# A change to a kernel

A Trainium2 kernel in raw Bass. Each change is traced through the code before it is run; then its result is given, and at the end why.

## The inputs

From the reference program:

~~~python
D_MODEL = 1024
BATCH = 1
SEQ = 2048
DEPTH = 1
N_MIXERS = 2
N_SSM_LAYERS = (DEPTH + N_MIXERS - 1) // N_MIXERS
N_ATTN_LAYERS = DEPTH // N_MIXERS
SSM_EXPAND = 2
SSM_D_INNER = SSM_EXPAND * D_MODEL
SSM_HEAD_DIM = 64
SSM_HEADS = SSM_D_INNER // SSM_HEAD_DIM
SSM_STATE = 128
SSM_GROUPS = 8
SSM_HEADS_PER_GROUP = SSM_HEADS // SSM_GROUPS
SSM_CONV = 4
SSM_CHUNK = 256
SSM_CONV_DIM = SSM_D_INNER + 2 * SSM_GROUPS * SSM_STATE
SSM_IN_DIM = SSM_D_INNER + SSM_CONV_DIM + SSM_HEADS
ATTN_HEADS = 16
ATTN_HEAD_DIM = D_MODEL // ATTN_HEADS
MOBA_BLOCK = 256
MOBA_TOPK = 3
Q_BLOCK = 128
N_EXPERTS = 32
N_EXPERT_GROUPS = 4
EXPERTS_PER_GROUP = N_EXPERTS // N_EXPERT_GROUPS
TOP_K = 2
D_EXPERT = 512
DEEPNORM_ALPHA = (2.0 * DEPTH) ** 0.25
DEEPNORM_BETA = (8.0 * DEPTH) ** -0.25
LN_EPS = 1e-5
RMS_EPS = 1e-5
NEG_INF = -1e30
kernel_name = "hybrid_ssd_moba_grouped_moe_deepnorm"
~~~

The reference program's inputs, by name, type and shape:

~~~text
x: float32 [1, 2048, 1024]
c: float32 [1, 1024]
w_ada: float32 [1, 1024, 6144]
b_ada: float32 [1, 6144]
ln_g: float32 [1, 2, 1024]
ln_b: float32 [1, 2, 1024]
ssm_w_in: float32 [1, 1024, 6176]
ssm_conv_w: float32 [1, 4, 4096]
ssm_conv_b: float32 [1, 4096]
ssm_dt_bias: float32 [1, 32]
ssm_a_log: float32 [1, 32]
ssm_d: float32 [1, 32]
ssm_norm_w: float32 [1, 2048]
ssm_w_out: float32 [1, 2048, 1024]
attn_w_qkv: float32 [0, 1024, 3072]
attn_w_o: float32 [0, 1024, 1024]
w_router: float32 [1024, 32]
b_router: float32 [32]
moe_w_gate: float32 [1, 32, 1024, 512]
moe_w_up: float32 [1, 32, 1024, 512]
moe_w_down: float32 [1, 32, 512, 1024]
~~~

## The kernel

This version passes the check below. Parts that the changes do not touch are left out, as marked.

~~~python
from contextlib import ExitStack
from dataclasses import dataclass
import concourse.bass as bass
from concourse import mybir
F32 = mybir.dt.float32
F32R = mybir.dt.float32r
I32 = mybir.dt.int32
ALU = mybir.AluOpType
ACT = mybir.ActivationFunctionType
AX = mybir.AxisListType
P = 128
D = 1024
SEQ = 2048
KK = D // P
TT = SEQ // P
DI = 2048
GROUPS = 8
STATE = 128
HEADS = 32
RH = HEADS // GROUPS
# ... lines 21 to 23 left out
SPANS = SEQ // SPAN
SUBS = SPAN // P
STEPS = GROUPS * SPANS
XBC = DI
COL_B = XBC + DI
COL_C = COL_B + GROUPS * STATE
COL_DT = COL_C + GROUPS * STATE
# ... lines 31 to 45 left out
def in_loop(i, low=0, high=1 << 30):
    return not isinstance(i, int) or low <= i < high
# ... lines 48 to 66 left out
                                base=1 - P, pattern=[[0, P]], channel_multiplier=1).then_inc(k.const_set, 1)
        nc.gpsimd.affine_select(out=k.below[:], in_=k.below[:], compare_op=ALU.is_gt, fill=0.0, base=0,
                                pattern=[[1, P]], channel_multiplier=-1).then_inc(k.const_set, 1)
        nc.gpsimd.tensor_copy(k.tidx[:], k.tidx_i[:]).then_inc(k.const_set, 1)
        nc.gpsimd.tensor_copy(k.tok[:], k.tok_i[:]).then_inc(k.const_set, 1)
        pool.wait_ge(k.const_set, 15)
def clear_semaphores(nc, k):
    with nc.Block() as block:
        @block.gpsimd
        def _(pool):
            for s in k.used:
                pool.sem_clear(s)
def stage(nc, k, build, *args):
    with ExitStack() as semaphores:
        k.used, k.semaphores = [], semaphores
        build(nc, k, *args)
        clear_semaphores(nc, k)
@dataclass
class Tail:
    ymm: tuple
# ... lines 87 to 94 stand in the diff
class Shared:
    pass
def uses(n):
    return sum(SLOT[q] == SLOT[n] for q in range(n + 1))
def earlier_in_slot(n):
    same = [q for q in range(n) if SLOT[q] == SLOT[n]]
    return same[-1] if same else None
def wait_low(eng, o, n):
    if n in BY_POOL:
        eng.wait_ge(o.wo_lo_pool, BY_POOL.index(n) + 1)
    else:
        eng.wait_ge(o.wo_lo, sum(q not in BY_POOL for q in range(n + 1)))
def projection_buffers(k, ctx, first):
    sb, ps, sem = k.makers(ctx)
    o = Shared()
    o.wr = sb("w_router", [P, KK, EXPERTS])
    o.bst, o.mv, o.ve, o.nmr = sb("bst", [P, 2, 6]), sb("mv", [P, 2]), sb("ve", [P, 1]), sb("nmr", [P, 1])
    o.rstd = sb("rstd", [P, 1])
    o.rb = sb("rb", [P, EXPERTS])
    o.mx, o.sm = sb("mx", [P, TT]), sb("sm", [P, TT])
# ... lines 115 to 132 left out
    o.yraw = sb("yraw", [P, YTILES // 2, P])
    wraw[2] = sb("wo_raw2", [P, D])
    pieces(0, 7, 8, 9, 10)
    o.yhi, o.ylo, o.wraw = (yhi0, [halves[1], halves[0]]), (ylo0, [halves[3], halves[2]]), wraw
# ... lines 137 to 144 left out
    (o.wo_scaled, o.wo_hi, o.wo_lo, o.wo_lo_pool, o.y_in, o.hi_done, o.lo_done, o.o_mm, o.adab_in, o.cols_ready,
     o.rows_tr, o.rows_set, o.rows_out) = (sem(n) for n in (
         "wo_scaled wo_hi_done wo_lo_done wo_lo_pool y_in yhi_done ylo_done o_mm adab_in cols_ready "
         "rows_tr rows_set rows_out").split())
    return o
def mixer_steps(nc, k, first):
    with ExitStack() as ctx:
# ... lines 152 to 154 left out
        PIECES = CONV + 2
# ... lines 156 to 164 left out
        with ExitStack() as early:
            lent, _, _ = k.makers(early)
            nv, u, _, _ = (lent(n, [P, GROUPS, SUBS * RH]) for n in "nv u unused0 unused1".split())
            e, row_end = lent("e", [P, GROUPS, SUBS * RH]), lent("row_end", [P, 2, GROUPS, SUBS * RH])
# ... lines 169 to 232 left out
        def of_block(n, b):
            return k.tab[:, n, :].rearrange("p (g n) -> p g n", g=GROUPS)[:, :, SUBS * RH * b:SUBS * RH * (b + 1)]
        def by_group(ap):
            return ap.rearrange("p (g n) -> p g n", g=GROUPS)
        def heads_of(row):
            return row[:].rearrange("p (g r) -> p g r", g=GROUPS).unsqueeze(2).to_broadcast([P, GROUPS, SUBS, RH])
# ... lines 239 to 242 left out
        (w_hi_s, w_lo_s, ac_in, zero_set, zero_out, proj, pj_read, halo, tap, th_done, silu, zmm, zth_done, zs_done,
         xs_tr, b_tr, g_mm, ymm, stmm, yn_tr, xs_out, bs_out, yt_out, diff, seg, ex, gm_done, wt, stm_done, st_done,
         t1_done, y_done, yn_done, sq_done, xdt_done, xend_done, xd_done, y3, gt, ms_done, rs_done) = (
             sem(n) for n in (
                 "w_hi_s w_lo_s ac_in zero_set zero_out proj pj_read halo tap th_done silu zmm zth_done zs_done "
                 "xs_tr b_tr g_mm ymm stmm yn_tr xs_out bs_out yt_out diff seg ex gm_done wt stm_done st_done "
                 "t1_done y_done yn_done sq_done xdt_done xend_done xd_done y3 gt ms_done rs_done").split())
        block = ctx.enter_context(nc.Block())
        w_cols = k.d["w_in"].rearrange("(kk p) n -> p kk n", p=P)
        LAST = STEPS - 1
# ... lines 253 to 260 left out
        def _(sp):
# ... lines 262 to 275 left out
            def rows(i):
# ... lines 277 to 280 left out
                if i >= 1:
                    sp.wait_ge(ymm, SUBS * i)
                sp.dma_start(dec[:].rearrange("p n t -> p (n t)"),
                             k.acd.rearrange("(i n) t -> i (n t)", i=STEPS)[(i % SPANS) * GROUPS + i // SPANS]
                             .partition_broadcast(P)).then_inc(ac_in, 16)
            def store(j, h):
                sp.wait_ge(yt_out, 2 * j + h + 1)
# ... lines 288 to 293 left out
            def clear(g):
                n = MAXT // 2 // GROUPS
                sp.dma_start(k.ysd[(MAXT // 2 + n * g) * P:(MAXT // 2 + n * g + n) * P, :]
                             .rearrange("(p t) (q n) -> p (t q) n", p=P, n=GW),
                             zero[:].unsqueeze(1).to_broadcast([P, n * D // GW, GW])).then_inc(zero_out, 16)
# ... lines 299 to 314 left out
            def load_w(n):
                if n == 0:
                    sp.wait_ge(w_lo_s, PIECES * GROUPS)
# ... lines 318 to 324 left out
            def load_y(i, half):
                if 2 * i + half:
                    sp.wait_ge(o.lo_done, 2 * i + half)
                sp.dma_start(o.yraw[:], k.ytd[i][:, half * KK:(half + 1) * KK, :]).then_inc(o.y_in, 16)
# ... lines 329 to 358 left out
            for i in range(STEPS + 1):
                g, q = i // SPANS, i % SPANS
                if 2 <= i + 1 < STEPS:
                    inputs(i + 1)
                if i == LAST:
# ... lines 364 to 366 left out
                    for h in range(2):
                        sp.wait_ge(y_stored[h], 32 * (STEPS - SPANS + 1))
                    load_y(0, 0)
                if i >= 2:
                    store(i - 2, 1)
                if i == LAST:
                    load_w(3)
                    load_y(0, 1)
                    load_w(4)
                if i < STEPS:
                    if q == 0:
                        if g:
                            piece(PIECES * g + PIECES - 1)
                    if q == 1:
                        clear(g)
                        if g + 1 < GROUPS:
                            for m in range(RAW):
                                piece(PIECES * (g + 1) + m)
                    if q == SPANS - 1 and g + 1 < GROUPS:
                        for m in range(RAW, CONV):
                            piece(PIECES * (g + 1) + m)
                    if i:
                        rows(i)
                    if q == SPANS - 1 and g + 1 < GROUPS:
                        piece(PIECES * (g + 1) + CONV)
# ... lines 392 to 397 stand in the diff
                    ada_load(i)
                if i == LAST:
                    load_w(5)
                    load_y(1, 0)
                    for n in range(6, 11):
                        load_w(n)
            store(LAST, 1)
            sp.wait_ge(zero_out, 16 * GROUPS)
            for h in range(2):
                sp.wait_ge(y_stored[h], 32 * STEPS)
        @block.gpsimd
        def _(pool):
            def products(j, h):
                part = cols(j, 2 * h, 2)
                pool.wait_ge(xs_out, 2 * j + h + 1)
                if j >= 1:
                    pool.wait_ge(ymm, 4 * j + 2 * h - 2)
                nc.gpsimd.tensor_tensor(heads(xdt, h), heads(xw, h),
                                        k.tab[:, 0, part].unsqueeze(2).to_broadcast([P, 2 * RH, HD]), ALU.mult
                                        ).then_inc(xdt_done, 1)
# ... lines 418 to 428 left out
            def gate(j, h):
                x = xw[:, 2 * h:2 * h + 2]
                pool.wait_ge(y_done, 2 * j + h + 1)
# ... lines 432 to 436 left out
            def root(j, h):
                part = slice(2 * h, 2 * h + 2)
                pool.wait_ge(sq_done, 4 * j + 2 * h + 2)
# ... lines 440 to 442 left out
            def low_w(n):
                pool.wait_ge(o.wo_hi, n + 1)
                nc.gpsimd.tensor_tensor(o.w_lo[n][:], o.wraw[SLOT[n]][:], o.w_hi[n][:].bitcast(F32), ALU.subtract
                                        ).then_inc(o.wo_lo_pool, 1)
            nc.gpsimd.memset(zero[:], 0.0).then_inc(zero_set, 1)
            pool.wait_ge(row_out, 16)
            for j in range(STEPS):
# ... lines 450 to 453 left out
                if j == LAST - 1:
                    low_w(0)
                for h in range(2):
                    gate(j, h)
                    root(j, h)
                    if j == LAST - 1 and h == 0:
                        low_w(2)
        @block.tensor
        def _(pe):
            def unit(i, m, half):
                n, b = CONV * i + m, i % 2
                if half == 0:
# ... lines 466 to 474 left out
                for q in range(12 * half, 12 * half + 12):
# ... lines 476 to 478 left out
                if half:
# ... lines 480 to 494 left out
            def turn_x(j, h):
                if h == 0:
                    pe.wait_ge(silu, CONV * (j + 1))
                    if j:
                        pe.wait_ge(yt_out, 2 * j)
# ... lines 500 to 508 left out
            def turn_b(j):
# ... lines 510 to 513 left out
                if j:
                    pe.wait_ge(gm_done, j)
# ... lines 516 to 521 left out
            def sub(j, a):
                n, h, o = SUBS * j + a, a // 2, (a % 2) * GW
                pe.wait_ge(wt, n + 1)
                if a % 2 == 0:
                    pe.wait_ge(xdt_done, 2 * j + h + 1)
                    if 2 * j + h:
                        pe.wait_ge(y_done, 2 * j + h)
# ... lines 529 to 532 left out
                nc.tensor.matmul(yx[:, o:o + GW], cx[j % 2][:, a * P:(a + 1) * P], st[:], start=True, stop=True
                                 ).then_inc(ymm, 1)
# ... lines 535 to 539 left out
            def turn_y(j, h):
# ... lines 541 to 543 left out
                else:
                    pe.wait_ge(yt_out, 2 * j + 1)
# ... lines 546 to 569 left out
            def sums(b):
                pe.wait_ge(chain, LINKS * b + 11)
                if b:
                    pe.wait_ge(gm_done, b)
# ... lines 574 to 582 left out
            def tile0(n):
                if n == 0:
                    pe.wait_ge(pj_read, 2 * CONV * STEPS)
                pe.wait_ge(o.lo_done, 1 + n // KK)
                wait_low(pe, o, n)
                for q, (yp, wp) in enumerate(((o.yhi, o.w_hi), (o.yhi, o.w_lo), (o.ylo, o.w_hi))):
# ... lines 589 to 593 left out
            def turn_rows():
                pe.wait_ge(o.cols_ready, 3)
                pe.wait_ge(zs_done, 2 * STEPS)
# ... lines 597 to 617 left out
            for i in range(1, STEPS):
                j, here = i - 1, i < STEPS
# ... lines 620 to 690 left out
        def _(act):
            def high(n):
# ... lines 693 to 700 left out
                nc.scalar.copy(w_hi[m], raw[n % RAW][:]).then_inc(w_hi_s, 1)
# ... lines 702 to 704 left out
            def out_proj(i, m):
# ... lines 706 to 708 left out
                nc.scalar.copy(ub[:, m, TAPS - 1:], pj[m % 2][:]).then_inc(pj_read, 1)
# ... lines 710 to 714 left out
            def tanh(i, m):
# ... lines 716 to 719 left out
                if m == 1 and i >= 2:
                    act.wait_ge(ymm, SUBS * (i - 1))
# ... lines 722 to 725 left out
            def out_x(j, h):
# ... lines 727 to 729 left out
                nc.scalar.copy(xw[:, 2 * h:2 * h + 2].rearrange("p a n -> p (a n)"), tx[:]).then_inc(xs_out, 1)
            def out_b(j):
# ... lines 732 to 734 left out
                nc.scalar.copy(bs[:].rearrange("p a n -> p (a n)"), tx[:]).then_inc(bs_out, 1)
            def out_y(j, h):
# ... lines 737 to 739 left out
                nc.scalar.copy(yt[h][:].rearrange("p a m t -> p (a m t)"), tx[:]).then_inc(yt_out, 1)
            def squares(j, h):
# ... lines 742 to 744 left out
                for a in range(2 * h, 2 * h + 2):
                    nc.scalar.activation(t1[h][:, a % 2], xw[:, a], ACT.Square, scale=0.5 * GW ** -0.5,
                                         accum_out=ss[:, a:a + 1]).then_inc(sq_done, 1)
# ... lines 748 to 753 left out
            def hm_high(b, first, last):
                for p in range(KK * b + first, KK * b + last):
# ... lines 756 to 765 left out
                    nc.scalar.copy(part(p, 0), xq[p % XR][:]).then_inc(hm_hi, 1)
            def dt_out(b):
# ... lines 768 to 770 left out
                nc.scalar.copy(dts[b % 2][0:2 * HEADS, :], dtP[b][0:2 * HEADS, :]).then_inc(dts_done, 1)
# ... lines 772 to 776 left out
            def powers(b):
# ... lines 778 to 780 left out
                nc.scalar.copy(row_end[:].rearrange("p a g n -> p (a g n)"), gp[:, P:3 * P]).then_inc(row_ready, 1)
# ... lines 782 to 785 left out
            def high_w(n):
                act.wait_ge(o.wo_in[SLOT[n]], 16 * uses(n))
                if n < 1:
                    act.wait_ge(zmm, 2 * LAST)
                elif n < 5:
                    act.wait_ge(proj, CONV * LAST + n)
                elif n < 11:
                    act.wait_ge(zmm, 2 * STEPS)
                elif n == 11:
                    act.wait_ge(tap, 3 * CONV * STEPS)
                elif n == 12:
                    act.wait_ge(ada_done, STEPS)
                elif n == 13:
                    act.wait_ge(silu, CONV * STEPS)
                    act.wait_ge(xs_tr, 2 * STEPS)
                    act.wait_ge(g_mm, STEPS)
                else:
                    act.wait_ge(ymm, SUBS * STEPS)
                w = o.wraw[SLOT[n]]
                if n in BY_POOL:
                    nc.scalar.activation(w[:], w[:], ACT.Copy, scale=k.nwcol[:, n:n + 1]).then_inc(o.wo_scaled, 1)
                    act.wait_ge(o.wo_scaled, BY_POOL.index(n) + 1)
# ... lines 808 to 816 stand in the diff
                act.wait_ge(o.rows_set, 1)
                act.dma_start(k.adad.rearrange("r (q t) -> (r q) t", t=P), o.turned[0:4 * KK, 0:P]).then_inc(o.rows_out, 16)
            act.dma_start(bcol[:], k.d["b_ada_cols"][:, 0:SLICES]).then_inc(bias_in, 16)
            act.dma_start(wdt[:], k.d["w_in"].rearrange("(kk p) n -> p kk n", p=P)[:, :, COL_DT:COL_DT + HEADS]
                          ).then_inc(small_in, 16)
            act.dma_start(k.par[:], k.d["conv_par"]).then_inc(small_in, 16)
            act.dma_start(k.nwcol[:], k.d["norm_w"]).then_inc(small_in, 16)
            act.dma_start(dtb[:], k.d["dt_bias"].partition_broadcast(P)).then_inc(small_in, 16)
            act.dma_start(al[:], k.d["a_log"].partition_broadcast(P)).then_inc(small_in, 16)
            act.dma_start(k.drow[:], k.d["d_skip"].partition_broadcast(P)).then_inc(small_in, 16)
            act.dma_start(k.adab[:], k.d["b_ada_cols"][:, SLICES:]).then_inc(o.adab_in, 16)
            act.wait_ge(c_in, 16)
            nc.scalar.activation(c_tanh[:], csr[:], ACT.Tanh, scale=0.5).then_inc(c_th, 1)
            hm_high(0, 0, 4)
            act.wait_ge(small_in, 16 * 6)
            nc.scalar.copy(wdt_hl[:, :, 0:HEADS], wdt[:]).then_inc(wdt_hi_s, 1)
            nc.scalar.activation(al[:], al[:], ACT.Exp).then_inc(al_done, 1)
            high(0)
            high(1)
            hm_high(0, 4, KK)
            high(2)
# ... lines 838 to 862 left out
            for i in range(1, STEPS + 1):
                j, here = i - 1, i < STEPS
# ... lines 865 to 877 left out
                if i == LAST:
                    high_w(1)
                    high_y(0)
                if i == STEPS:
# ... lines 882 to 894 left out
                if i == STEPS:
# ... lines 896 to 905 left out
                if i == STEPS:
                    high_w(9)
                    high_w(10)
                    high_w(11)
                if here:
                    out_proj(i, 2)
                    next_high(i, 2)
                    tanh(i, 2)
                if i == LAST:
                    high_w(3)
                    high_y(1)
                if i < SPANS:
                    powers(i)
                if j >= 0:
                    squares(j, 0)
                if i == STEPS:
                    high_w(12)
                    high_w(13)
                if here:
                    gates(i, 0)
                if j >= 0:
                    squares(j, 1)
                if here:
# ... lines 929 to 934 stand in the diff
                    out_y(j, 0)
                if here:
# ... lines 937 to 942 stand in the diff
            def low(n):
                dve.wait_ge(w_hi_s, n + 1)
                nc.vector.tensor_tensor(w_lo[n % PIECES], raw[n % RAW][:], w_hi[n % PIECES].bitcast(F32), ALU.subtract
                                        ).then_inc(w_lo_s, 1)
            def next_low(i, m):
                if i % SPANS == SPANS - 1 and i < LAST:
                    low(PIECES * (i // SPANS + 1) + m)
            def edge(i, m):
                if i % SPANS == 0:
                    nc.vector.memset(ub[:, m, 0:TAPS - 1], 0.0).then_inc(halo, 1)
                else:
                    nc.vector.tensor_copy(ub[:, m, 0:TAPS - 1], ub[:, m, SPAN:SPAN + TAPS - 1]).then_inc(halo, 1)
            def conv(i, m):
                n = CONV * i + m
                dve.wait_ge(pj_read, 2 * (n + 1))
                dve.wait_ge(halo, n + 1)
                par = k.par[:, i // SPANS, PAR[m] * (TAPS + 1):(PAR[m] + 1) * (TAPS + 1)]
                for t in range(TAPS - 1):
                    if t:
                        dve.wait_ge(tap, 3 * n + t)
# ... lines 963 to 977 left out
            def segments(i):
                dve.wait_ge(ac_in, 16 * (i + 1))
                nc.vector.tensor_tensor(dec[:], dec[:], k.tab[:, 1, cols(i)].unsqueeze(2)
                                        .to_broadcast([P, SUBS * RH, P]), ALU.subtract).then_inc(diff, 1)
# ... lines 982 to 984 left out
            def masked(j):
                dve.wait_ge(g_mm, j + 1)
                nc.vector.tensor_tensor(gm[:], gp[:].rearrange("p (a t) -> p a t", a=SUBS),
                                        k.mask[:].unsqueeze(1).to_broadcast([P, SUBS, P]), ALU.mult
                                        ).then_inc(gm_done, 1)
                dve.wait_ge(ex, j + 1)
                dve.wait_ge(gm_done, j + 1)
# ... lines 992 to 1002 left out
            def state(n):
# ... lines 1004 to 1007 left out
                else:
                    dve.wait_ge(ymm, n + 1)
                    nc.vector.memset(st[:], 0.0).then_inc(st_done, 1)
            def combine(j, h):
                dve.wait_ge(ymm, SUBS * j + 2 * h + 2)
                if j + 1 < SPANS:
                    dve.wait_ge(ac_mm, j + 2)
                if j:
                    dve.wait_ge(sq_done, 4 * j + 2 * h - 2)
                nc.vector.tensor_tensor(heads(t1[h], 0), yx[:].rearrange("p (n q) -> p n q", q=HD),
                                        k.tab[:, 2, cols(j, 2 * h, 2)].unsqueeze(2).to_broadcast([P, 2 * RH, HD]),
                                        ALU.mult).then_inc(t1_done, 1)
                dve.wait_ge(t1_done, 2 * j + h + 1)
                t = t1[h][:].rearrange("p a n -> p (a n)")
                nc.vector.tensor_tensor(t, t, yi[:], ALU.add).then_inc(y_done, 1)
            def normed(j, h):
                dve.wait_ge(rs_done, 2 * j + h + 1)
                for a in range(2 * h, 2 * h + 2):
                    nc.vector.tensor_scalar(xw[:, a], xw[:, a], rs[:, a:a + 1], None, ALU.mult).then_inc(yn_done, 1)
            def ada(n):
                dve.wait_ge(ada_in, 16 * (n + 1))
                nc.vector.tensor_tensor_reduce(out=wada[:], in0=wada[:], in1=csr[:], scale=1.0, scalar=0.0,
                                               op0=ALU.mult, op1=ALU.add, accum_out=k.ada[:, n:n + 1]
                                               ).then_inc(ada_done, 1)
            def low_w(n):
                dve.wait_ge(o.wo_hi, n + 1)
# ... lines 1034 to 1042 stand in the diff
                dve.wait_ge(ada_done, STEPS)
                for part, one in ((slice(0, KK), 1.0), (slice(KK, 2 * KK), 0.0), (slice(2 * KK, 4 * KK), 1.0)):
                    nc.vector.scalar_tensor_tensor(out=k.ada[:, part], in0=k.ada[:, part], scalar=one,
                                                   in1=k.adab[:, part], op0=ALU.add, op1=ALU.add
                                                   ).then_inc(o.cols_ready, 1)
            count = [0]
            def link(ins):
                count[0] += 1
                ins.then_inc(chain, 1)
                dve.wait_ge(chain, count[0])
            def ada_slice(n):
                dve.wait_ge(slice_in[n % KK], 16 * (n // KK + 1))
                col = n // 2 + KK * (n % 2)
                w = wring[n % KK]
                nc.vector.tensor_tensor_reduce(out=w[:], in0=w[:], in1=csr[:], scale=1.0, scalar=0.0, op0=ALU.mult,
                                               op1=ALU.add, accum_out=mcol[:, col:col + 1]).then_inc(slice_done, 1)
            def hm_full(p):
                kk = p % KK
                dve.wait_ge(x_in[p % XR], 16 * (p // XR + 1))
                x = xq[p % XR]
                nc.vector.tensor_scalar(x[:], x[:], mcol[:, KK + kk:KK + kk + 1], mcol[:, kk:kk + 1], ALU.mult, ALU.add
                                        ).then_inc(full, 1)
            def hm_low(p):
                dve.wait_ge(hm_hi, p + 1)
                nc.vector.tensor_tensor(part(p, 1), xq[p % XR][:], part(p, 0).bitcast(F32), ALU.subtract
# ... lines 1068 to 1078 left out
            def time_steps(b):
                dve.wait_ge(dt_tr, b + 1)
                nc.vector.tensor_tensor(of_block(0, b).rearrange("p g (t r) -> p g t r", t=SUBS),
                                        yx[:, b * P:(b + 1) * P].rearrange("p (t g r) -> p g t r", t=SUBS, g=GROUPS),
# ... lines 1083 to 1108 left out
            def to_end(b):
                dve.wait_ge(row_ready, b + 1)
                link(nc.vector.tensor_tensor(of_block(3, b), end, of_block(1, b), ALU.subtract))
# ... lines 1112 to 1141 left out
            nc.vector.tensor_tensor(wdt_hl[:, :, HEADS:], wdt[:], wdt_hl[:, :, 0:HEADS].bitcast(F32), ALU.subtract
# ... lines 1143 to 1175 left out
            for i in range(1, STEPS):
                j, here = i - 1, i < STEPS
# ... lines 1178 to 1187 left out
                if i == LAST:
                    low_w(1)
# ... lines 1190 to 1207 left out
                if i == LAST:
                    low_y(0)
# ... lines 1210 to 1224 left out
                if i == LAST:
                    low_w(3)
                    low_y(1)
# ... lines 1228 to 1254 left out
            ada_columns()
            low_w(4)
            masked(LAST)
            low_w(5)
            weigh(LAST, 0)
            weigh(LAST, 1)
            low_w(6)
            weigh(LAST, 2)
            weigh(LAST, 3)
            decayed(SUBS * LAST)
            low_w(7)
            state(SUBS * LAST)
            decayed(SUBS * LAST + 1)
            low_w(8)
            state(SUBS * LAST + 1)
            decayed(SUBS * LAST + 2)
            combine(LAST, 0)
            low_w(9)
            state(SUBS * LAST + 2)
            low_w(10)
# ... lines 1275 to 1288 stand in the diff
    HALF = YTILES // 2
    w_hi, w_lo, yraw, yhi, ylo, wraw = o.w_hi, o.w_lo, o.yraw, o.yhi, o.ylo, o.wraw
    r, h2, h2t, wr, rb = o.r, o.h2, o.h2t, o.wr, o.rb
    bst, mv, ve, nmr, rstd, mx, sm, m1, m2 = o.bst, o.mv, o.ve, o.nmr, o.rstd, o.mx, o.sm, o.m1, o.m2
    E, NE = EXPERTS, TT * EXPERTS
    op, tp, cand, lgP = o.op, o.tp, o.cand, o.lgP
    position, total = first
    flat = yraw[:].rearrange("p m t -> p (m t)")
    mixed = h2t[:].rearrange("p q t -> p (q t)")
    y_in, hi_done, lo_done, o_mm = o.y_in, o.hi_done, o.lo_done, o.o_mm
    row_in, mix = sem("row_in"), sem("mix")
    eq = flat[:, 0:NE]
    gs, gh, i1 = (flat[:, (2 * E + n * EGROUPS) * EARLY:(2 * E + (n + 1) * EGROUPS) * EARLY] for n in range(3))
    rb_in, p_ready, exp_done, eq_ready, pos_mm, chain = (sem(n) for n in (
        "rb_in p_ready exp_q eq_ready pos_mm chain_q").split())
    (wr_in, t_done, r_done, bn_done, mv_done, ve_done, rstd_done, nmr_done,
     xn_done, xa_out, ha_done, h2_done, h2_out, tr_done, ht_done, lg_mm, xm_done, xa_done) = (sem(n) for n in (
         "wr_in t_done r_done bn_done mv_done ve_done rstd_done nmr_done "
         "xn_done xa_out ha_done h2_done h2_out trh_done ht_done lg_mm xm_done xa_done").split())
    x_in = sem("xo_in")
    def loop(eng, step, extra=0):
# ... lines 1310 to 1313 left out
            step(2 * h + 1, 1)
        for i in range(TT - 2, TT + extra):
            step(i, i % 2)
    def probs(n):
        return flat[:, 0:n * E] if n == EARLY else flat[:, NE:NE + n * E]
    def others(n):
        return flat[:, n * E:2 * n * E] if n == EARLY else flat[:, NE + n * E:NE + 2 * n * E]
    @block.sync
    def _(sp):
        def load_y(i, half):
            sp.wait_ge(lo_done, 2 * i + half)
            sp.dma_start(yraw[:], k.ytd[bass.ds(i, 1)].rearrange("a p m t -> (a p) m t")
                         [:, half * HALF:(half + 1) * HALF, :]).then_inc(y_in, 16)
        def step(i, b):
            if in_loop(i, 1, TT - 1):
                load_y(i + 1, 0)
            if not in_loop(i, 1):
                sp.wait_ge(*tail.ymm)
                sp.wait_ge(*tail.y_stored[0])
            if in_loop(i, 1):
# ... lines 1334 to 1340 stand in the diff
        sp.dma_start(k.g1[:], k.adad[0].partition_broadcast(P)).then_inc(row_in, 16)
        for row, src, last in ((k.b2, k.adad[1], 12), (k.a1, k.d["ln_g"][0], 13), (k.b1, k.d["ln_b"][0], 14),
                               (k.a2, k.adad[2], 15)):
            wait_low(sp, o, last)
            sp.dma_start(row[:], src.partition_broadcast(P)).then_inc(row_in, 16)
        sp.wait_ge(*tail.y_done)
        sp.dma_start(wr[:], k.d["w_router"].rearrange("(kk p) e -> p kk e", p=P)).then_inc(wr_in, 16)
        sp.dma_start(rb[:], k.d["b_router"].partition_broadcast(P)).then_inc(rb_in, 16)
        loop(sp, step)
    @block.gpsimd
    def _(pool):
        def step(i, b):
            pool.wait_ge(ve_done, i + 1)
            nc.gpsimd.tensor_tensor(rstd[:], ve[:], k.negh[:, 0:1], ALU.pow).then_inc(rstd_done, 1)
            pool.wait_ge(xn_done, i + 1)
            pool.wait_ge(ha_done, i + 1)
            nc.gpsimd.tensor_tensor(r[:], r[:], k.a1[:], ALU.mult).then_inc(xm_done, 1)
            pool.wait_ge(xm_done, i + 1)
            nc.gpsimd.tensor_tensor(r[:], r[:], k.b1[:], ALU.add).then_inc(xa_done, 1)
        loop(pool, step)
    @block.tensor
    def _(pe):
        def products(b, n):
            q = 0
            for yp, wp in ((yhi, w_hi), (yhi, w_lo), (ylo, w_hi)):
# ... lines 1366 to 1370 left out
        def turn(j):
            pe.wait_ge(h2_done, j + 1)
            if in_loop(j, 1):
                pe.wait_ge(ht_done, 2 * j)
            else:
                pe.wait_ge(*tail.y_done)
            for n in range(2):
                for q in range(4):
                    tr = nc.tensor.transpose(tp[n][:, q * P:(q + 1) * P],
                                             h2[:, (4 * n + q) * P:(4 * n + q + 1) * P], k.ident[:])
                tr.then_inc(tr_done, 1)
        def logits(j):
            pe.wait_ge(ht_done, 2 * (j + 1))
            if not in_loop(j, 1):
                pe.wait_ge(wr_in, 16)
            if isinstance(j, int) and j >= EARLY:
                pe.wait_ge(p_ready, 1)
            for kk in range(KK):
                mm = nc.tensor.matmul(lgP[:, bass.ds(j * EXPERTS, EXPERTS)], h2t[:, kk, :], wr[:, kk, :],
                                      start=kk == 0, stop=kk == KK - 1)
            mm.then_inc(lg_mm, 1)
        def step(i, b):
            here, before = in_loop(i, 0, TT), in_loop(i, 1, TT + 1)
            if not in_loop(i, 1):
                return
            if not in_loop(i, 2):
                pe.wait_ge(*tail.yt_out)
                pe.wait_ge(*tail.gm_done)
            if here:
                pe.wait_ge(lo_done, 2 * (i + 1))
                if in_loop(i, 2):
                    pe.wait_ge(t_done, 2 * (i - 1))
# ... lines 1403 to 1412 stand in the diff
            pe.wait_ge(eq_ready, 1 if t0 == 0 else 2)
            if t0 == 0:
                pe.wait_ge(t_done, 2 * (TT - 1))
                nc.tensor.matmul(position[:], k.below[:], eq, start=True, stop=False, skip_group_check=True)
            else:
                nc.tensor.matmul(position[:, t0 * E:], k.below[:], eq[:, t0 * E:], start=False, stop=False,
                                 skip_group_check=True)
            for t in range(t0, t1):
                part = eq[:, t * E:(t + 1) * E]
                if t + 1 < TT:
                    nc.tensor.matmul(position[:, (t + 1) * E:].rearrange("p (n e) -> p n e", e=E), k.ones[:],
                                     part.unsqueeze(1).to_broadcast([P, TT - 1 - t, E]), start=False,
                                     stop=t == TT - 2, skip_group_check=True)
                mm = nc.tensor.matmul(total[:, 0:E], k.ones[:], part, start=t == 0, stop=t == TT - 1,
                                      skip_group_check=True)
            mm.then_inc(pos_mm, 1)
        loop(pe, step, 1)
        rank(EARLY, TT)
    @block.scalar
    def _(act):
        def split_half(i, b, half):
            act.wait_ge(y_in, 16 * (2 * i + half + 1))
            if half == 0 and in_loop(i, 2):
# ... lines 1436 to 1445 stand in the diff
            j = i - 1
            if in_loop(j, 0, TT):
                act.wait_ge(nmr_done, j + 1)
                nc.scalar.activation(r[:], r[:], ACT.Identity, bias=nmr[:], scale=rstd[:]).then_inc(xn_done, 1)
                act.wait_ge(h2_done, j + 1)
                if in_loop(j, 1, TT):
                    act.wait_ge(h2_out, 16 * j)
                act.dma_start(k.h2d[bass.ds(j * P, P), :], h2[:]).then_inc(h2_out, 16)
                if in_loop(j, 1, TT):
                    act.wait_ge(lg_mm, j)
                if not in_loop(j, 1):
                    act.wait_ge(*tail.y_stored[1])
                for n in range(2):
                    act.wait_ge(tr_done, 2 * j + n + 1)
                    nc.scalar.copy(h2t[:, 4 * n:4 * n + 4, :].rearrange("p q t -> p (q t)"), tp[n][:]
                                   ).then_inc(ht_done, 1)
                if isinstance(j, int) and j == TT - 1:
# ... lines 1463 to 1469 stand in the diff
        def power(r, n):
            act.wait_ge(p_ready, r + 1)
            p = probs(n)
            nc.scalar.activation(p, p, ACT.Exp).then_inc(exp_done, 1)
        loop(act, step, 1)
        act.wait_ge(xa_out, 16 * TT)
        act.wait_ge(h2_out, 16 * TT)
    @block.vector
# ... lines 1478 to 1485 stand in the diff
            for half in range(2):
                low_half(i, b, half)
        def mix_rows():
            for y in tail.y_stored:
                dve.wait_ge(*y)
            dve.wait_ge(*tail.ymm)
            dve.wait_ge(*tail.yn_tr)
            dve.wait_ge(row_in, 16 * 5)
            nc.vector.tensor_tensor(mixed, k.a2[:], k.b1[:], ALU.mult).then_inc(mix, 1)
            dve.wait_ge(mix, 1)
            nc.vector.tensor_tensor(k.b2[:], k.b2[:], mixed, ALU.add).then_inc(mix, 1)
            nc.vector.tensor_tensor(k.a2[:], k.a2[:], k.a1[:], ALU.mult).then_inc(mix, 1)
            dve.wait_ge(mix, 3)
            for v in (k.a1, k.b1):
                nc.vector.tensor_scalar(v[:], v[:], ALPHA, None, ALU.mult).then_inc(mix, 1)
            dve.wait_ge(mix, 5)
        def tile(j, jb):
            if in_loop(j, 1):
                dve.wait_ge(tr_done, 2 * j)
                dve.wait_ge(h2_out, 16 * j)
# ... lines 1506 to 1508 left out
                                        k.g1[:, n * 512:(n + 1) * 512], ALU.mult).then_inc(t_done, 1)
            dve.wait_ge(x_in, 16 * (j + 1))
            dve.wait_ge(t_done, 2 * (j + 1))
            nc.vector.scalar_tensor_tensor(out=r[:], in0=r[:], scalar=ALPHA, in1=h2[:], op0=ALU.mult,
                                           op1=ALU.add).then_inc(r_done, 1)
            dve.wait_ge(r_done, j + 1)
            for n in range(2):
                nc.vector.bn_stats(bst[:, n, :], r[:, n * 512:(n + 1) * 512]).then_inc(bn_done, 1)
            dve.wait_ge(bn_done, 2 * (j + 1))
            dve.sem_inc(k.passed, 1)
            nc.vector.bn_aggr(mv[:], bst[:].rearrange("p a b -> p (a b)")).then_inc(mv_done, 1)
            dve.wait_ge(mv_done, j + 1)
            nc.vector.tensor_scalar(ve[:], mv[:, 1:2], EPS, None, ALU.add).then_inc(ve_done, 1)
            dve.wait_ge(rstd_done, j + 1)
            nc.vector.scalar_tensor_tensor(out=nmr[:], in0=mv[:, 0:1], scalar=-1.0, in1=rstd[:], op0=ALU.mult,
                                           op1=ALU.mult).then_inc(nmr_done, 1)
            dve.wait_ge(xn_done, j + 1)
            nc.vector.tensor_tensor(h2[:], r[:], k.a2[:], ALU.mult).then_inc(ha_done, 1)
            dve.wait_ge(ha_done, j + 1)
            nc.vector.tensor_tensor(h2[:], h2[:], k.b2[:], ALU.add).then_inc(h2_done, 1)
# ... lines 1529 to 1535 stand in the diff
            if isinstance(i, int) and i == TT - 2:
                choose(0, 0, EARLY)
        count = [0]
        v = nc.vector
        def link(ins):
            count[0] += 1
            ins.then_inc(chain, 1)
            dve.wait_ge(chain, count[0])
        def over(ap, n, m):
            return ap.unsqueeze(2).to_broadcast([P, n, m])
        def along(ap, n, m):
            return ap.unsqueeze(1).to_broadcast([P, n, m])
        def rows(ap, m):
            return ap.rearrange("p (n m) -> p n m", m=m)
        def first_max(values, m, n, w, idx, hot):
            link(v.tensor_reduce(m, values, AX.X, ALU.max))
            link(v.tensor_tensor(hot, values, over(m, n, w), ALU.is_equal))
            c = rows(cand[:, 0:n * w], w)
            link(v.scalar_tensor_tensor(out=c, in0=hot, scalar=-float(EPG), in1=along(k.tidx[:, 0:w], n, w),
                                        op0=ALU.mult, op1=ALU.add))
            link(v.tensor_reduce(idx, c, AX.X, ALU.min))
            link(v.tensor_scalar(idx, idx, float(EPG), None, ALU.add))
            link(v.tensor_tensor(hot, along(k.tidx[:, 0:w], n, w), over(idx, n, w), ALU.is_equal))
        def choose(r, t0, n):
# ... lines 1560 to 1572 left out
            v.tensor_tensor(rows(p, E), rows(p, E), over(m, n, E), ALU.subtract).then_inc(p_ready, 1)
# ... lines 1574 to 1597 left out
def experts(nc, k, first):
    with ExitStack() as ctx:
# ... lines 1600 to 1602 left out
        PIECES = GU + 2
# ... lines 1604 to 1618 left out
        tok1, before = sb("tok1", [P, TT]), sb("before", [P, 1])
# ... lines 1620 to 1630 left out
        hi_done = [sem(f"w_hi_done{q}") for q in range(PIECES)]
# ... lines 1632 to 1676 left out
        def low_part(eng, v, q, t):
            if in_loop(t, 1):
                eng.wait_ge(used[q], t)
            eng.wait_ge(hi_done[q], t + 1)
            v.tensor_tensor(lo[q][:], raw[q][:], hi[q][:].bitcast(F32), ALU.subtract).then_inc(lo_done[q], 1)
# ... lines 1682 to 1709 left out
        def _(pe):
            def turn(t, b):
                pe.wait_ge(x_in[b], 16 * (t // 2 + 1))
                if in_loop(t, 1):
                    pe.wait_ge(xt_lo_done, 2 * t)
                for n in range(2):
                    for q in range(4):
                        tr = nc.tensor.transpose(xp[n][:, q * P:(q + 1) * P],
                                                 xg[b][:, (4 * n + q) * P:(4 * n + q + 1) * P], k.ident[:])
                    tr.then_inc(x_tr, 1)
# ... lines 1720 to 1735 left out
            def step(t, b):
# ... lines 1737 to 1742 left out
                turn(t + 1, 1 - b)
# ... lines 1744 to 1763 left out
            turn(0, 0)
# ... lines 1765 to 1767 left out
        def _(act):
            def high_part(q, t):
# ... lines 1770 to 1772 left out
                nc.scalar.copy(hi[q][:], raw[q][:]).then_inc(hi_done[q], 1)
            def xt_high(t):
                for n in range(2):
# ... lines 1776 to 1778 left out
                    nc.scalar.copy(xt_hi[:, 4 * n:4 * n + 4, :].rearrange("p q t -> p (q t)"), xp[n][:]
# ... lines 1780 to 1811 left out
        def _(dve):
            def xt_low(t):
                for n in range(2):
# ... lines 1815 to 1818 left out
                    nc.vector.tensor_tensor(part[0], xp[n][:], part[1].bitcast(F32), ALU.subtract
# ... lines 1820 to 1826 left out
            def step(t, b):
# ... lines 1828 to 1849 left out
                nc.vector.scalar_tensor_tensor(out=ht_lo[:].rearrange("p q t -> p (q t)"), in0=hp[:], scalar=0.5,
                                               in1=ht_hi[:].rearrange("p q t -> p (q t)").bitcast(F32),
                                               op0=ALU.mult, op1=ALU.subtract).then_inc(ht_lo_done, 1)
# ... lines 1853 to 1868 left out
            link(v.tensor_tensor(base[:], end[:], nt[:], ALU.subtract))
# ... lines 1870 to 1884 left out
            for c in range(2):
# ... lines 1886 to 1889 left out
                for n in range(2):
                    half = pf[:, c * TT + 8 * n:c * TT + 8 * n + 8]
                    v.tensor_tensor(lanes[c][n], along(k.tidx[:], 8, P), over(half, 8, P), ALU.is_equal
# ... lines 1893 to 1895 left out
            link(v.tensor_scalar(before[:], k.tok[:, 0:1], -1.0, None, ALU.add))
            link(v.tensor_scalar(cmp[:], end[:], before[:], None, ALU.is_le))
# ... lines 1898 to 1917 left out
def output(nc, k, out):
    with ExitStack() as ctx:
# ... lines 1920 to 1928 left out
        (row_in, mg_done, ms_done, r_done, nm_done, sq_done, ve_done, rstd_done, og_done, o_done) = (
# ... lines 1930 to 1971 left out
        def _(act):
# ... lines 1973 to 1976 left out
            def squares(i):
                act.wait_ge(nm_done, i + 1)
                if i >= 1:
                    act.wait_ge(sq_done, i)
                if i >= 2:
                    act.wait_ge(ve_done, i - 1)
                nc.scalar.activation(sq[:], r[i % 2][:], ACT.Square, bias=nmean[i % 2][:],
                                     accum_out=spread[i % 2][:]).then_inc(sq_done, 1)
# ... lines 1985 to 1990 left out
        def _(dve):
# ... lines 1992 to 2008 left out
            def variance(i):
                dve.wait_ge(sq_done, i + 1)
# ... lines 2011 to 2036 left out
class Kit:
    def __init__(self, nc, d, ctx):
# ... lines 2039 to 2066 left out
        self.par = sb("par", [P, GROUPS, CONV * (TAPS + 1)])
# ... lines 2068 to 2102 left out
def laid_out(inputs):
# ... lines 2104 to 2107 left out
    xs = wb[:, :DI].reshape(5, GROUPS, 2, P)
    bs = wb[:, DI:DI + GROUPS * STATE].reshape(5, GROUPS, 1, P)
    cc = wb[:, DI + GROUPS * STATE:].reshape(5, GROUPS, 1, P)
    par = np.concatenate([xs, bs, cc], 2).transpose(3, 1, 2, 0).reshape(P, GROUPS, CONV * 5)
# ... lines 2112 to 2134 left out
~~~

## The check

Each version is built for the chip and then run in the instruction-level simulator with its race detector on. The run must end, and the outputs must be finite and agree with the reference within bounds. A version can fail by a data race, a semaphore race, a deadlock, NaN or inf, wrong values, a read of memory that it has not written, or a refusal by the build. The simulator fills memory that was never written with NaN and refuses most reads of bytes that still belong to an earlier tile.

## Change 1, to the kernel above

~~~diff
--- before.py
+++ after.py
@@ -87,8 +87,6 @@
     yn_tr: tuple
     y_done: tuple
     gt: tuple
-    zero_out: tuple
-    sq_done: tuple
     yt_out: tuple
     gm_done: tuple
     y_stored: list
@@ -392,6 +390,7 @@
                 if i == STEPS:
                     for n in range(11, YTILES):
                         load_w(n)
+                    load_y(1, 1)
                 if i >= 1:
                     store(i - 1, 0)
                 if 1 <= i < STEPS:
@@ -808,9 +807,13 @@
                     nc.scalar.copy(o.w_hi[n][:], w[:]).then_inc(o.wo_hi, 1)
                 else:
                     nc.scalar.activation(o.w_hi[n][:], w[:], ACT.Copy, scale=k.nwcol[:, n:n + 1]).then_inc(o.wo_hi, 1)
-            def high_y(half):
-                act.wait_ge(o.y_in, 16 * (half + 1))
-                nc.scalar.copy(o.yhi[0][half][:], o.yraw[:]).then_inc(o.hi_done, 1)
+            def high_y(half, i=0):
+                act.wait_ge(o.y_in, 16 * (2 * i + half + 1))
+                if i:
+                    act.wait_ge(ymm, SUBS * STEPS)
+                    act.wait_ge(y_done, 2 * STEPS)
+                    act.wait_ge(zero_out, 16 * GROUPS)
+                nc.scalar.copy(o.yhi[i][half][:], o.yraw[:]).then_inc(o.hi_done, 1)
             def rows_of_ada():
                 act.wait_ge(o.rows_tr, 1)
                 nc.scalar.copy(o.turned[0:4 * KK, 0:P], o.cand[0:4 * KK, 0:P]).then_inc(o.rows_set, 1)
@@ -929,6 +932,7 @@
                     out_proj(i, 3)
                     next_high(i, 3)
                 if i == STEPS:
+                    high_y(0, 1)
                     high_w(14)
                     high_w(15)
                 if j >= 0:
@@ -937,6 +941,7 @@
                     act.wait_ge(seg, i + 1)
                     nc.scalar.activation(dec[:], dec[:], ACT.Exp).then_inc(ex, 1)
                     tanh(i, 3)
+            high_y(1, 1)
             out_y(LAST, 1)
         @block.vector
         def _(dve):
@@ -1034,9 +1039,11 @@
                 nc.vector.scalar_tensor_tensor(out=o.w_lo[n][:], in0=o.wraw[SLOT[n]][:], scalar=k.nwcol[:, n:n + 1],
                                                in1=o.w_hi[n][:].bitcast(F32), op0=ALU.mult, op1=ALU.subtract
                                                ).then_inc(o.wo_lo, 1)
-            def low_y(half):
-                dve.wait_ge(o.hi_done, half + 1)
-                nc.vector.tensor_tensor(o.ylo[0][half][:], o.yraw[:], o.yhi[0][half][:].bitcast(F32), ALU.subtract
+            def low_y(half, i=0):
+                dve.wait_ge(o.hi_done, 2 * i + half + 1)
+                if i and half:
+                    dve.wait_ge(sq_done, SUBS * STEPS)
+                nc.vector.tensor_tensor(o.ylo[i][half][:], o.yraw[:], o.yhi[i][half][:].bitcast(F32), ALU.subtract
                                         ).then_inc(o.lo_done, 1)
             def ada_columns():
                 dve.wait_ge(o.adab_in, 16)
@@ -1275,14 +1282,16 @@
             low_w(11)
             combine(LAST, 1)
             low_w(12)
+            low_y(0, 1)
             normed(LAST, 0)
             low_w(13)
+            low_w(14)
             normed(LAST, 1)
-            low_w(14)
             low_w(15)
+            low_y(1, 1)
         out_projection(nc, k, o, block, first, Tail(
             ymm=(ymm, SUBS * STEPS), yn_tr=(yn_tr, 2 * STEPS), y_done=(y_done, 2 * STEPS), gt=(gt, 2 * STEPS),
-            zero_out=(zero_out, 16 * GROUPS),            sq_done=(sq_done, 4 * STEPS), yt_out=(yt_out, 2 * STEPS), gm_done=(gm_done, STEPS),
+            yt_out=(yt_out, 2 * STEPS), gm_done=(gm_done, STEPS),
             y_stored=[(y, 32 * STEPS) for y in y_stored]))
 def out_projection(nc, k, o, block, first, tail):
     sem = k.semaphore
@@ -1334,7 +1343,7 @@
                 sp.wait_ge(xa_out, 16 * i)
             sp.dma_start(r[:], k.d["x"].rearrange("(a p) n -> a p n", p=P)[bass.ds(i, 1)]
                          .rearrange("a p n -> (a p) n")).then_inc(x_in, 16)
-            if in_loop(i, 0, TT - 1):
+            if in_loop(i, 1, TT - 1):
                 load_y(i + 1, 1)
         sp.wait_ge(o.rows_out, 16)
         sp.wait_ge(*tail.gt)
@@ -1403,10 +1412,13 @@
                 products(b, 0)
             if isinstance(i, int) and i == TT:
                 rank(0, EARLY)
-            if before:
+            final = isinstance(i, int) and i == TT - 1
+            if before and not final:
                 turn(i - 1)
             if here:
                 products(b, 1)
+            if final:
+                turn(i - 1)
             if before:
                 logits(i - 1)
         def rank(t0, t1):
@@ -1436,10 +1448,6 @@
                 act.wait_ge(o_mm, 2 * (i - 1))
             nc.scalar.copy(yhi[b][half][:], yraw[:]).then_inc(hi_done, 1)
         def split(i, b):
-            if not in_loop(i, 2):
-                act.wait_ge(*tail.ymm)
-                act.wait_ge(*tail.y_done)
-                act.wait_ge(*tail.zero_out)
             for half in range(2):
                 split_half(i, b, half)
         def step(i, b):
@@ -1463,7 +1471,7 @@
                     power(1, TT - EARLY)
                 act.wait_ge(xa_done, j + 1)
                 act.dma_start(k.xad[bass.ds(j, 1)].rearrange("a p n -> (a p) n"), r[:]).then_inc(xa_out, 16)
-            if in_loop(i, 0, TT - 1):
+            if in_loop(i, 1, TT - 1):
                 split(i + 1, 1 - b)
             if isinstance(i, int) and i == TT - 2:
                 power(0, EARLY)
@@ -1478,8 +1486,6 @@
     def _(dve):
         def low_half(i, b, half):
             dve.wait_ge(hi_done, 2 * i + half + 1)
-            if half and not in_loop(i, 2):
-                dve.wait_ge(*tail.sq_done)
             nc.vector.tensor_tensor(ylo[b][half][:], yraw[:], yhi[b][half][:].bitcast(F32), ALU.subtract
                                     ).then_inc(lo_done, 1)
         def low(i, b):
@@ -1529,7 +1535,7 @@
         def step(i, b):
             if in_loop(i, 1):
                 tile(i - 1, 1 - b)
-            if in_loop(i, 0, TT - 1):
+            if in_loop(i, 1, TT - 1):
                 low(i + 1, 1 - b)
             if not in_loop(i, 1):
                 mix_rows()
~~~

### Trace

1. The hunks, in order:
 - `Tail` loses the fields `zero_out` and `sq_done`.
 - SP at `i == STEPS` gains `load_y(1, 1)` after `load_w(15)`. It touches `o.yraw`, `lo_done` and `y_in`.
 - ACT `high_y` takes `i`. For tile 1 it waits on `ymm`, `y_done` and `zero_out`, and writes `o.yhi[1][half]`.
 - ACT gains `high_y(0, 1)` before `high_w(14)`, and `high_y(1, 1)` before `out_y(LAST, 1)`.
 - DVE `low_y` takes `i`. It writes `o.ylo[1][half]`, with a `sq_done` wait for half 1.
 - DVE gains `low_y(0, 1)` and `low_y(1, 1)`, and `low_w(14)` moves ahead of `normed(LAST, 1)`.
 - The `Tail(...)` call drops the same two fields.
 - SP, ACT and DVE step 0 of `out_projection` lose the load, split and low of tile 1, and their waits go too.
 - PE at `i == TT - 1` runs `turn` after `products(b, 1)`.

2. Names. `tail.zero_out` is read only in the removed lines of `split`, and `tail.sq_done` only in the removed lines of `low_half`. The uses `*tail.ymm`, `*tail.y_done`, `*tail.yn_tr`, `*tail.gt`, `*tail.yt_out` and `*tail.gm_done` remain and are still passed. `ymm`, `y_done`, `zero_out` and `sq_done` are locals of `mixer_steps` and visible to the ACT and DVE bodies. Closed.

3. Counts on the `yraw` chain. The loads in order are (0,0), (0,1), (1,0), (1,1), so `y_in` reaches 16, 32, 48, 64.
 - `high_y(0, 1)` waits 16*(2+0+1) = 48, and `high_y(1, 1)` waits 64.
 - `hi_done` then stands at 3 and 4, and `low_y` waits for 3 and 4.
 - `load_y(1, 1)` waits `lo_done` 3, so `yraw` has been read by both ACT and DVE before it is overwritten.
 - Only one load is in flight at a time, so no wait is met by mixed DMA increments.
 - In `out_projection`, step 1 loads (2,0) after `lo_done` 4 and (2,1) after 5. `split_half(2, 0, 0)` waits `y_in` 80. No load of tile 1 is doubled or missing: `in_loop(0, 1, TT - 1)` is false in all three engines, and is true for 1 to 14. Closed.

4. Is `ytd[1]`, half 1, complete at the load? That half holds feature tiles 8 to 15, that is groups 4 to 7, and token tile 1 lies in span 0. Its last writer is group 7, span 0: step 28 of 32. At `i == LAST` SP has already waited `y_stored[h] >= 32 * 29`, which covers steps 0 to 28, before `load_y(0, 0)`. The body of `store` and the waits in `out_y` are left out, so whether one step's increments can stand in for another's is not printed. The earlier `load_y(0, 1)` needs the same group 7, span 0 stores under the same wait, and the new load comes later on the same queue. The printed lines order the data.

5. Could the new SP wait form a cycle? SP: `load_w(11)` to `load_w(15)`, `load_y(1, 1)`, `store(31, 0)`.
 - `load_y(1, 1)` needs DVE `low_y(0, 1)`, which follows `combine(LAST, 1)` and `low_w(12)`. `low_w(12)` needs ACT `high_w(12)`, which stands before `high_y(0, 1)`.
 - `high_y(0, 1)` needs `y_in` 48 (issued at LAST), `ymm` 128, `y_done` 64 from `combine(LAST, 1)`, and `zero_out` 128 from the eight `clear(g)`, all issued earlier at `q == 1`.
 - `combine(LAST, 1)` comes before `low_w(12)` on DVE, and the next ACT item, `high_w(14)`, already required `ymm` 128.
 - None of these needs `store(31, 0)`. Closed.

6. The second half of the chain. ACT: `high_y(0,1)`, `high_w(14)`, `high_w(15)`, `out_y(31,0)`, `high_y(1,1)`, `out_y(31,1)`.
 - `out_y(31,0)` needs PE to turn half 0, after `normed(LAST,0)`, which DVE runs after `low_y(0,1)`.
 - `high_y(1,1)` needs `load_y(1,1)`, free by step 5 once `load_w(15)` passes. That load stood before `store(31,0)` already, and at most needs an earlier `low_w`.
 - `normed(LAST,1)` now follows `low_w(14)`, which needs ACT `high_w(14)`. That ACT instruction does not wait for `normed(LAST,1)`.
 - `low_w(15)` needs `high_w(15)`, and `low_y(1,1)` needs `hi_done` 4 and `sq_done` 128. The squares of both halves are issued before.
 - Every edge points backwards. No deadlock.

7. Overlaid memory: do `halves[0..3]` become free early enough? Their mapping onto mixer buffers is left out.
 - The old code guarded the high halves by `ymm`, `y_done`, `zero_out`, and the second low half by `sq_done`. All four guards reappear: 4*32 = 128 equals SUBS*STEPS with four squares per step.
 - What was implicit before was ACT's place after `out_y(LAST, 1)`, which follows the turn of `xw`. If a half covered `xw`, `high_y(0, 1)` or `low_y(0, 1)` would now overwrite data still needed by `normed` and `turn_y`.
 - The explicit guards name the last users of `zero`, of the `ymm` operands and of `t1`. For half 0 `yt` would need `y_stored`, which old `split` lacked although its DMA reads could be outstanding, so `yt` is excluded there. No printed line places `xw` there.
 - Pool's `gate(31, 1)` may read `t1` after `y_done`. `squares(31, 1)` stands ahead of `high_y` on ACT and squares the gated `xw`, so the gate is behind it. The Trainium skill ("PSUM — Partial Sum Buffer") gives ScalarE and VectorE strict FIFO queues, so issue order holds there, and the transfer to DVE is by `hi_done`. The residual risk is the unseen map.

8. `low_w(14)` before `normed(LAST, 1)`: does `w_lo[14]` cover `xw[2:4]`? In the old order `low_w(14)` followed `normed` with no `yn_tr` wait, while PE still had to turn those bytes. An overlay there would already have raced with the transpose, so the swap does not touch the same bytes on that account. `normed` uses `xw` and `rs` only. Closed as far as printed.

9. `tile0` waits `lo_done` at 1 and 2. Values 3 and 4 now may come while it runs, which a `>=` wait tolerates, and the increments come from DVE alone in order. Its operands `o.w_hi[n]` and `o.w_lo[n]` are not written by the new instructions. Tile 1's new writes go to `yhi[1]` and `ylo[1]`, not to index 0.

10. PE at i = 15: `lo_done` 32 and `t_done` 28 are waited before `products(1, 0)`. Does `products(1, 1)` rely on `turn(14)`, whose `h2_done` 15 implies `t_done` 30?
 - `products(b, n)` is called with b alternating. `t_done` 2(i-1) frees the banks of tile 13, which has the same parity as 15. Waiting only for that before `products(b, 0)` fits outputs that alternate with b. The matmul lines are left out.
 - `rank` waits `t_done` 30 before using `position`, and still runs at i = 16.
 - `turn(14)` then feeds `tr_done` 30, which ACT and DVE `tile(15)` await. `products(1, 1)` needs nothing from either beyond `lo_done` 32, so there is no cycle. `logits(14)` still follows `turn(14)`.

11. `mix_rows` on DVE now follows without `low(1)` in front. It waits for `y_stored`, `ymm`, `yn_tr` and `row_in` itself. The `r` load on SP waits for `ymm` and `y_stored[0]`. Neither took protection from the removed lines.

12. Weighing: semaphore counts agree, no cycle is found, and every removed guard has moved with its instruction. The riskiest access is `high_y(0, 1)` writing `halves[1]` before the last transposes. It is closed by `act.wait_ge(ymm, SUBS * STEPS)` with the `y_done` and `zero_out` waits, short of a hidden overlay on `xw`, which would be a race. The forecast is a pass.

Verdict before the run: it passes the check (chance of passing: 80 in 100).

### Result

The version passed the check. It also gave the right result on a Trainium2 chip.

## Why change 1 passed

A near version deadlocked:

~~~text
DeadlockException: Deadlock detected!
simulate(): machine quiescent with 6 timeline(s) still parked — deadlock:
  Core 0: ACT waits for SP, SP waits for ACT.
  The program has branches, so an instruction said to be still to come may never run.
  Core 0: ACT is stuck at I-13511 (EventSemaphore, just before kernel.py:817): y_in (Sem110) is 48 and must be >= 64. SP I-17091 (DMACopy, kernel.py:1335) would add 16, but comes 4 instructions after I-754, where SP is stuck; 8 more instructions would add to it.
[cut]
~~~

From that version to this one:

~~~diff
--- before.py
+++ after.py
@@ -88,6 +88,4 @@
     y_done: tuple
     gt: tuple
-    zero_out: tuple
-    sq_done: tuple
     yt_out: tuple
     gm_done: tuple
@@ -393,4 +391,5 @@
                     for n in range(11, YTILES):
                         load_w(n)
+                    load_y(1, 1)
                 if i >= 1:
                     store(i - 1, 0)
@@ -1293,5 +1292,5 @@
         out_projection(nc, k, o, block, first, Tail(
             ymm=(ymm, SUBS * STEPS), yn_tr=(yn_tr, 2 * STEPS), y_done=(y_done, 2 * STEPS), gt=(gt, 2 * STEPS),
-            zero_out=(zero_out, 16 * GROUPS),            sq_done=(sq_done, 4 * STEPS), yt_out=(yt_out, 2 * STEPS), gm_done=(gm_done, STEPS),
+            yt_out=(yt_out, 2 * STEPS), gm_done=(gm_done, STEPS),
             y_stored=[(y, 32 * STEPS) for y in y_stored]))
 def out_projection(nc, k, o, block, first, tail):
@@ -1347,5 +1346,4 @@
             if in_loop(i, 1, TT - 1):
                 load_y(i + 1, 1)
-        load_y(1, 1)
         sp.wait_ge(o.rows_out, 16)
         sp.wait_ge(*tail.gt)
~~~

The easiest break is a cycle between SP and ACT. ACT now runs `high_y(1, 1)` before `out_y(LAST, 1)`, and it waits for `y_in` at 16*(2+1+1) = 64. SP's `store(LAST, 1)` waits for `yt_out` at 2*STEPS, and the last of those increments comes from `out_y(LAST, 1)`. So the fourth `yraw` load must leave SP before that store.

Here `load_y(1, 1)` stands after the `load_w(n)` loop at `i == STEPS`, ahead of both `store(LAST, 0)` and `store(LAST, 1)`. It needs only `lo_done` 3, which `low_y(0, 1)` gives without either store.

The near version issued that load in `out_projection`, behind `store(LAST, 1)` in SP's stream. Its message shows ACT stuck with `y_in` at 48, needing 64, and the SP copy that would add 16 coming 4 instructions after I-754, where SP is stuck. The message does not name the wait at I-754, but it says that SP waits for ACT, and of the waits that SP still has before that load only `yt_out` in `store(LAST, 1)` is raised by ACT and not yet met: `out_y(LAST, 0)` stands ahead of `high_y(1, 1)`, and `lo_done` comes from DVE. Moving the load is the only difference that bears on this; the removed `Tail` fields have no reader left.

The rule comes from the code and the message: an engine's stream does not pass a wait that is unmet. The old memory guards moved too: `ymm`, `y_done` and `zero_out` into `high_y`, `sq_done` into `low_y`.

The trace in hindsight. The forecast was right. Steps 5 and 6 decided it: they placed `load_y(1, 1)` before the last stores and followed ACT through `high_y(1,1)` to `out_y(31,1)`. They did not spell out that a later place for the load would close the cycle the near version met. Steps 7 and 8 rested on an unprinted buffer map and inferred the absence of an overlay on `xw`; step 6's "at most needs an earlier `low_w`" and step 10's alternating banks rested on left-out lines, as did the 32 steps of step 4. The clean simulator run with its race detector settles these doubts for the check; the correct chip run shows no harm there, though one run does not prove the map.

To carry over. When a consumer is moved ahead of another instruction on its engine, check that the load it waits for is issued before any wait on the loading engine that the displaced instruction must satisfy.
